# A change to a kernel

A Trainium2 kernel in raw Bass. Each change is traced through the code before it is run; then its result is given, and at the end why.

## The inputs

From the reference program:

~~~python
D_MODEL = 2048
BATCH = 1
SEQ = 256
DEPTH = 1
DEC_BATCH = 8
DEC_SEQ = 4
PAST_LEN = 2048
PAGE_SIZE = 128
D_MIX = D_MODEL
D_RG = D_MIX // 2
D_SC = D_MIX - D_RG
RG_HEADS = 16
RG_HEAD_DIM = D_RG // RG_HEADS
RG_CONV_W = 4
RG_C = 8.0
SC_GROUPS = 16
SC_CONV_W = 3
D_IN = 2 * D_RG + 3 * D_SC
N_MEM = 256
XA_HEADS = 4
XA_HEAD_DIM = D_MODEL // XA_HEADS
N_GROUPS = 4
EXPERTS_PER_GROUP = 4
N_EXPERTS = N_GROUPS * EXPERTS_PER_GROUP
TOP_K = 2
D_FF = D_MODEL // 4
EPS = 1e-6
kernel_name = "hymba_rglru_shortconv_memxattn_hmoe_step"
~~~

The reference program's inputs, by name, type and shape:

~~~text
x_prompt: float32 [1, 256, 2048]
x_sample: float32 [8, 4, 2048]
state_rglru_h: float32 [1, 8, 1024]
state_rglru_conv: float32 [1, 8, 3, 1024]
state_sconv: float32 [1, 8, 2, 1024]
cache_mem_k: float32 [1, 8, 256, 4, 512]
cache_mem_v: float32 [1, 8, 256, 4, 512]
mem_prompt: float32 [1, 256, 2048]
norm_mix: float32 [1, 2048]
w_in: float32 [1, 2048, 5120]
rg_conv_w: float32 [1, 4, 1024]
rg_conv_b: float32 [1, 1024]
rg_w_a: float32 [1, 16, 64, 64]
rg_b_a: float32 [1, 1024]
rg_w_x: float32 [1, 16, 64, 64]
rg_b_x: float32 [1, 1024]
rg_lambda: float32 [1, 1024]
sc_conv_w: float32 [1, 3, 1024]
norm_rg_out: float32 [1, 1024]
norm_sc_out: float32 [1, 1024]
w_out: float32 [1, 2048, 2048]
norm_xattn: float32 [1, 2048]
norm_mem: float32 [1, 2048]
xa_w_q: float32 [1, 2048, 2048]
xa_w_k: float32 [1, 2048, 2048]
xa_w_v: float32 [1, 2048, 2048]
xa_w_o: float32 [1, 2048, 2048]
norm_moe: float32 [1, 2048]
router_group_w: float32 [1, 2048, 4]
router_group_b: float32 [1, 4]
router_expert_w: float32 [1, 2048, 16]
router_expert_b: float32 [1, 16]
expert_w_gate: float32 [1, 16, 2048, 512]
expert_w_up: float32 [1, 16, 2048, 512]
expert_w_down: float32 [1, 16, 512, 2048]
norm_final: float32 [2048]
~~~

## The kernel

This version passes the check below. Parts that the changes do not touch are left out, as marked.

~~~python
import math
from contextlib import ExitStack
import numpy as np
import concourse.bass as bass
from concourse import mybir
ALU = mybir.AluOpType
ACT = mybir.ActivationFunctionType
AX = mybir.AxisListType
F32 = mybir.dt.float32
I32 = mybir.dt.int32
P = 128
D = 2048
DB = D // P
TP = 256
NB, ST = 8, 4
T = TP + NB * ST
RG = D // 2
GB = RG // P
CW, SW = 4, 3
NM = 256
NH = 4
HB = DB // NH
NG, EG = 4, 4
NE = NG * EG
TOP_K = 2
FF = D // 4
EPS = 1e-6
RG_C = 8.0
SCALE = 1.0 / math.sqrt(D // NH)
XP = TP + NB * (CW - 1 + ST) + CW - 1
XO = XP - (CW - 1)
UP = TP + NB * (SW - 1 + ST) + SW - 1
UO = UP - (SW - 1)
SLOTS = 8
TW = 512
KT = 4
RAW = 4
TH = T // 2
C = 64
NJ = 2 * -(-((TOP_K * T + NE * (C - 1)) // C) // 2)
NOWHERE = 1000
# ... lines 42 to 48 left out
NROWS = _r
S_CONV, S_H, S_SC = 0, (1 + NB) * (CW - 1), (1 + NB) * CW
NSTATE = S_SC + (1 + NB) * (SW - 1)
PE_EVENTS, MOE_SLOTS = 7, 12
NX = NJ - NE
# ... lines 54 to 76 left out
SUMS, _s = {}, 0
for _n, _c in (("w_in", 16), ("w_mid", 8), ("w_last", 16), ("w_k", 16), ("w_v", 16), ("w_out", 16), ("w_q", 16), ("w_o", 16)):
    SUMS[_n] = _s
    _s += _c
HREADY = {"w_in": 0, "w_mid": 0, "w_last": 0, "w_out": 1, "w_q": 2, "w_o": 3, "moe": 4, "final": 5}
ATTENTION_SLOTS = (7, 0, 1, 2, 4, 5, 3, 6)
class Count:
    def __init__(self, sem):
        self.sem, self.n, self.i, self.per = sem, 0, None, 0
    def tick(self, ins, by=1):
        ins.then_inc(self.sem, by)
        self.n += by
        return ins
    def value(self, n=None):
        n = self.n if n is None else n
        return n if self.i is None else n + self.i * self.per
    def enter(self, i, per):
        self.i, self.per, self.start = i, per, self.n
    def leave_dynamic(self, times):
        assert self.n - self.start == self.per, (self.n - self.start, self.per)
        self.n, self.i = self.start, times
    def leave(self, times):
        assert self.n - self.start == self.per, (self.n - self.start, self.per)
        self.n = self.start + times * self.per
        self.i = None
def build(nc, a, o):
    ctx = ExitStack()
    with ctx:
        def sb(name, shape, dt=F32):
            return ctx.enter_context(nc.sbuf_tensor(name, shape, dt))
        def sem(name):
            return ctx.enter_context(nc.semaphore(name))
# ... lines 109 to 132 left out
        A = sb("A", [P, 17088])
        def cut(at, *shape):
            n = math.prod(shape)
            v = A[:, at:at + n]
            if len(shape) == 2:
                v = v.rearrange("p (a b) -> p a b", b=shape[1])
            if len(shape) == 3:
                v = v.rearrange("p (a b c) -> p a b c", b=shape[1], c=shape[2])
            return v, at + n
# ... lines 142 to 150 left out
        HG = GB // 2
# ... lines 152 to 190 left out
        A = A_all
# ... lines 192 to 199 left out
        before, at = cut(at, P)
        before_rep, at = cut(at, P)
        place_iota, at = cut(at, 2, C)
        assert at <= 17088
        h_rep = xe
        y_nat = ring[:, 0:3, :]
        moe_slots = [ring[:, 7, :]] + [more_slots[:, n, :] for n in range(3)]
        moe_slots.append(kv_stage[:, :, :, :].rearrange("p a b c -> p (a b c)"))
        moe_slots += [ring[:, n, :] for n in (0, 1, 4, 2, 5, 3, 6)]
        halves = lambda x: x.rearrange("p (j k) n -> p j k n", j=3)
        mem_sums, h_sums_out, h_sums_q, h_sums_o = map(halves, (mem_sums, h_sums_out, h_sums_q, h_sums_o))
        states_nat = kv_stage[:, :, :, :].rearrange("p a b c -> p (a b c)")[:, 0:RG]
        ps = ctx.enter_context(nc.psum_tensor("ps", [P, 8, 512], F32))
        ring_loaded = [sem(f"ring_loaded{s}") for s in range(SLOTS)]
        tile_used = sem("tile_used")
        unit_done = sem("unit_done")
        half_free = [sem("half0_free"), sem("half1_free")]
        x_loaded, mem_loaded, pack_loaded, wbd_loaded, wr_loaded = map(
            sem, ("x_loaded", "mem_loaded", "pack_loaded", "wbd_loaded", "wr_loaded"))
        consts_set, wbd_zeroed, wr_zeroed = map(sem, ("consts_set", "wbd_zeroed", "wr_zeroed"))
        partial_ready = sem("partial_ready")
        dve_step, pool_step = sem("dve_step"), sem("pool_step")
        squares_ready = sem("squares_ready")
        mem_sq_ready = sem("mem_sq_ready")
        h_ready = sem("h_ready")
        weights_summed, first_pair_done = sem("weights_summed"), sem("first_pair_done")
        combined, memory_combined, mem_summed = sem("combined"), sem("memory_combined"), sem("mem_summed")
        root_ready = sem("root_ready")
        m_ready, xc_ready, pads_ready = sem("m_ready"), sem("xc_ready"), sem("pads_ready")
        lam_in, lam_exp = sem("lam_in"), sem("lam_exp")
        clamp_ready, exp_ready, mult_in_ready, mult_ready, scanned = map(
            sem, ("clamp_ready", "exp_ready", "mult_in_ready", "mult_ready", "scanned"))
        kv_stored = [sem("kv_stored0"), sem("kv_stored1")]
        states_ready, states_stored = sem("states_ready"), sem("states_stored")
        max_ready, probs_scaled = sem("max_ready"), sem("probs_scaled")
        gate_in, gate_exp, mask_ready, jobs_ready = map(sem, ("gate_in", "gate_exp", "mask_ready", "jobs_ready"))
        pick_ready, silu_ready = sem("pick_ready"), sem("silu_ready")
        y_stored = sem("y_stored")
        moe_loaded = [sem(f"moe_loaded{n}") for n in range(MOE_SLOTS)]
        h_rep_ready = sem("h_rep_ready")
        place_out, act_out, product_out, low_banks_out, high_banks_out = map(
            sem, ("place_out", "act_out", "product_out", "low_banks_out", "high_banks_out"))
        def G(n, w=4):
            return gt[:, :, 4 * n:4 * n + w]
        def gates_unit(h, n):
            return UNIT[("gates", "gates_b")[h]] + n
        def gain(name, b):
            return vec[:, b % GB, ROWS[name] + b // GB:ROWS[name] + b // GB + 1]
        def plus(n, i, per):
            return n if i is None else n + i * per
        def start_unit(pe, u, i=None, per=0):
            if u >= 2:
                pe.wait_ge(half_free[u % 2], plus(2 * (u // 2), i, per))
        def read_out(eng, u, i=None, per=0):
            eng.wait_ge(half_free[u % 2], plus(2 * (u // 2) + 2, i, per))
        def after_event(eng, e, i=None, per=0):
            eng.wait_ge(unit_done, plus(e + 1, i, per))
        def after_tile(eng, t, i=None, per=0):
            eng.wait_ge(tile_used, plus(t + 1, i, per))
        def bank(u, b):
            return ps[:, 4 * (u % 2) + b, :]
        def half(u, n=T, banks=4):
            return ps[:, 4 * (u % 2):4 * (u % 2) + banks, 0:n]
        def from_banks(u, n=P):
            return ps[:, 4 * (u % 2):4 * (u % 2) + 4, :].rearrange("p b (k n) -> p b k n", k=4)[:, :, :, 0:n]
        def quads(x):
            return x.rearrange("p (b k) n -> p b k n", k=4)
        def wait_tile(pe, t, i=None, per=8):
            pe.wait_ge(ring_loaded[t % SLOTS], plus(16 * (t // SLOTS + 1), i, 16 * per // SLOTS))
        def tile_of(t):
            return ring[:, t % RAW, :].rearrange("p (k n) -> p k n", k=KT)
        def summed(name, j):
            return weight_sums[:, (SUMS[name] + j) % RAW, :].rearrange("p (s n) -> p s n", s=3)
        def quarter_blocks(t):
            w = tile_of(t).rearrange("p (kp kk) (mp mm n) -> p kk mm kp mp n", kk=2, mp=2, mm=2)
            return [[w[:, kk, mm] for kk in range(2)] for mm in range(2)]
        def half_blocks(t):
            w = tile_of(t).rearrange("p (kp kk) (nn n) -> p kk nn kp n", kk=2, nn=2)
            return [[w[:, kk, nn] for nn in range(2)] for kk in range(2)]
        def attention_tile(t):
            return ring[:, ATTENTION_SLOTS[(t - TILE["keys_0"]) % SLOTS], :]
        def one(u, x, n):
            return ps[:, 4 * (u % 2) + x // 512, x % 512:x % 512 + n]
        def group_unit(name, g, mp):
            return UNIT[name] + 2 * g + mp
        def after_combined(eng, name, g, mp):
            eng.wait_ge(combined, 2 * (GROUP[name] + g) + mp + 1)
        def moe_tile(m):
            return moe_slots[m % MOE_SLOTS]
        def wait_moe_tile(pe, m, i=None):
            pe.wait_ge(moe_loaded[m % MOE_SLOTS], plus(16 * (m // MOE_SLOTS + 1), i, 32))
        def sample_cols(x, lead, per):
            return x.rearrange("p (b t) -> p b t", t=lead + ST)[:, :, lead + ST - per:]
        def tiles_of(w):
            return w.rearrange("(g k p) m -> g p k m", k=KT, p=P)
        w_in, w_out, w_q, w_k, w_v, w_o = (tiles_of(a[n][0]) for n in (
            "w_in", "w_out", "xa_w_q", "xa_w_k", "xa_w_v", "xa_w_o"))
        e_gate = a["expert_w_gate"][0].rearrange("e (p g k) f -> e g p k f", k=KT, p=P)
        e_up = a["expert_w_up"][0].rearrange("e (p g k) f -> e g p k f", k=KT, p=P)
# ... lines 299 to 303 left out
        def _(sp):
# ... lines 305 to 326 left out
            def load_tile(t, dst, src, i=None, per=8):
                if t >= SLOTS:
                    v = t - SLOTS + 1
                    sp.wait_ge(tile_used, v if i is None else v + i * per)
                sp.dma_start(dst, src).then_inc(ring_loaded[t % SLOTS], 16)
            def load_matrix(name, w, pairs, free=None):
# ... lines 333 to 351 left out
            def attention_load(t, src):
                n = t - TILE["keys_0"]
                first = TILE["keys_0"] - RAW + 1
                if n >= SLOTS:
                    sp.wait_ge(tile_used, t - SLOTS + 1)
                else:
                    sp.wait_ge(tile_used, (TILE["w_k"], first, first + 1, first + 2, first + 2, first + 2, first + 3,
                                           first + 3)[n])
                sp.dma_start(attention_tile(t), src).then_inc(ring_loaded[t % SLOTS], 16)
            def cache_tiles(t, n, j):
                for c in range(2):
                    attention_load(t + c, cache[n][j, c])
            def prompt_tiles(t, n):
                for c in range(2):
                    attention_load(t + c, mem_out[n][:, c, :])
# ... lines 367 to 383 left out
            def moe_load(m, src, i=None):
                if m >= MOE_SLOTS:
                    sp.wait_ge(tile_used, plus(TILE["moe"] + m - MOE_SLOTS + 1, i, 24))
                elif m < 5:
                    sp.wait_ge(tile_used, TILE["w_o"])
                    if m == 4:
                        sp.wait_ge(states_stored, 16 * 6)
                else:
                    sp.wait_ge(tile_used, TILE["moe"] - RAW + 1 + (0, 1, 1, 2, 2, 3, 3)[m - 5])
                sp.dma_start(moe_tile(m), src).then_inc(moe_loaded[m % MOE_SLOTS], 16)
            def branch_tiles(e, m, tiles, i=None):
                for j in tiles:
                    src = (e_gate, e_up)[j % 2][bass.ds(e, 1), j // 2].rearrange("o p k f -> (o p) (k f)")
                    moe_load(m + j, src, i)
            def down_tiles(experts, m, i=None):
                for j in range(8):
                    moe_load(m + j, e_down[bass.ds(experts[j % 2], 1), :, j // 2].rearrange("o p m -> (o p) m"), i)
# ... lines 401 to 403 left out
            def expert(g):
                return sp.value_load(expert_of[0:1, bass.ds(g, 1)], min_val=0, max_val=NE - 1)
# ... lines 406 to 424 left out
        def _(pool):
# ... lines 426 to 443 left out
            def sum_tile(name, j, i=None):
                t = TILE[name] + j
                if SUMS[name] + j >= RAW or i is not None:
                    pool.wait_ge(tile_used, plus(t - RAW + 1, i, 8))
                wait_tile(pool, t, i)
                tt = nc.gpsimd.tensor_tensor
                if name in ("w_k", "w_v"):
# ... lines 451 to 456 left out
                    pool.wait_ge(pool_step, step.value())
                    tt(t4, b21, t2, ALU.subtract).then_inc(weights_summed, 1)
                else:
                    (a11, a12), (a21, a22) = quarter_blocks(t)
# ... lines 461 to 466 left out
                    pool.wait_ge(pool_step, step.value())
                    tt(s4, a12, s2, ALU.subtract).then_inc(weights_summed, 1)
            def sum_matrix(name, pairs, first=0):
                with pool.Fori(first, pairs) as i:
                    step.enter(i, 16)
                    step.n -= first * 16
                    for j in range(8):
                        sum_tile(name, j, i)
                    step.n += first * 16
                    step.leave(pairs - first)
            for j in range(8):
                sum_tile("w_in", j)
            sum_matrix("w_in", 5, 1)
            for name in ("w_k", "w_v"):
                sum_matrix(name, 2)
            pool.wait_ge(tile_used, TILE["keys_0"])
# ... lines 483 to 492 left out
        def _(pe):
            mm = nc.tensor.matmul
            def turn(u, src_of, rows, blocks=DB):
                start_unit(pe, u)
                for b in range(blocks):
                    t = nc.tensor.transpose(bank(u, b // 4)[:, b % 4 * P:b % 4 * P + rows], src_of(b),
                                            ident[0:rows, 0:rows])
                t.then_inc(unit_done, 1)
            pe.wait_ge(consts_set, 6)
            pe.wait_ge(x_loaded, 32)
            for c in range(3):
                rows = P if c < 2 else NB * ST
                turn(UNIT["x"] + c, lambda b: x_nat[0:rows, c, b * P:(b + 1) * P], rows)
            pe.wait_ge(mem_loaded, 16)
# ... lines 507 to 510 left out
            def stat(name, parts, squares, partial, i=None, per=0, groups=True):
                u = UNIT[name]
                start_unit(pe, u, i, per)
                for b, (w, sq, blocks, n) in enumerate(parts):
                    for k in blocks:
                        if groups and k % 4 == 0:
                            pe.wait_ge(squares, partial[0] + k // 4 + 1)
                        elif k == 0:
# ... lines 519 to 529 left out
            def project(name, pairs, sums):
                with pe.Fori(0, pairs) as i:
                    for cg in range(2):
                        u = UNIT[name] + 2 * cg
                        for g in range(4):
                            j = 4 * cg + g
                            t = TILE[name] + j
                            wait_tile(pe, t, i)
                            pe.wait_ge(h_ready, 4 * HREADY[name] + g + 1)
                            (a11, a12), (s3, a22) = quarter_blocks(t)
                            s1, s2, s4 = (summed(name, j)[:, n, :].rearrange("p (kp mp n) -> p kp mp n", kp=2, mp=2)
                                          for n in range(3))
                            for mp in range(2):
                                if g == 0:
                                    start_unit(pe, u + mp, i, 4)
                                def product(x, w, rhs, kp, first):
                                    return mm(one(u + mp, x, TH), w[:, kp, mp, :], rhs, start=(first and g == 0 and kp == 0),
                                              stop=(g == 3 and kp == 1), skip_group_check=True)
                                for kp in range(2):
                                    k = KT * g + 2 * kp
                                    product(288, a11, hT[:, k, 0:TH], kp, True)
                                    product(0, a12, hT[:, k + 1, 0:TH], kp, False)
                                    product(512, a22, sums[:, 2, k // 2, :], kp, True)
                                if mp == 0:
                                    pe.wait_ge(weights_summed, plus(SUMS[name] + j + 1, i, 8))
                                for kp in range(2):
                                    k = KT * g + 2 * kp
                                    product(144, s4, hT[:, k + 1, TH:T], kp, False)
                                    product(800, s3, hT[:, k, TH:T], kp, False)
                                    product(1024, s2, sums[:, 1, k // 2, :], kp, True)
                                    m = product(656, s1, sums[:, 0, k // 2, :], kp, False)
                                if g == 3 and mp == 0:
                                    m.then_inc(first_pair_done, 1)
                            m.then_inc(tile_used, 1)
            def gates(h):
                for n in range(2):
                    u = gates_unit(h, n)
                    start_unit(pe, u)
                    for b in range(HG):
                        m = mm(bank(u, b)[:, 0:XO], wbd[:, n, HG * h + b, :], xc[:, HG * h + b, :], start=True, stop=True)
                    m.then_inc(unit_done, 1)
            project("w_in", 2, h_sums_in)
            pe.wait_ge(wbd_loaded, 16 * 4)
            pe.wait_ge(xc_ready, 1)
            gates(0)
            project("w_mid", 1, h_sums_in)
            gates(1)
            project("w_last", 2, h_sums_in)
            def project_memory(name):
                with pe.Fori(0, 2) as i:
                    for cg in range(2):
                        u = UNIT[name] + cg
                        start_unit(pe, u, i, 2)
                        for g in range(4):
# ... lines 584 to 589 left out
                            def product(x, own, w, kp, first):
                                return mm(one(u, x, TW // 2), own, w[:, kp, :], start=(first and g == 0 and kp == 0),
                                          stop=(g == 3 and kp == 1), skip_group_check=True)
                            for kp in range(2):
                                k = KT * g + 2 * kp
                                product(1280, mT[:, k, 0:P], b11, kp, True)
                                product(0, mT[:, k + 1, 0:P], b21, kp, True)
                                product(256, mem_sums[:, 2, k // 2, :], b22, kp, False)
                            pe.wait_ge(weights_summed, plus(SUMS[name] + j + 1, i, 8))
                            for kp in range(2):
                                k = KT * g + 2 * kp
# ... lines 601 to 606 left out
            stat("mix_stat", [(mean_g, sq_mix, range(GB), T), (mean_g, sq_mix, range(GB, DB), T)], squares_ready, (2, 3, 0),
                 groups=False)
            project_memory("w_v")
            u = UNIT["states"]
            start_unit(pe, u)
# ... lines 612 to 614 left out
            t.then_inc(unit_done, 1)
            project("w_out", 2, h_sums_out)
            stat("xattn_stat", [(mean_d, sq_res, range(DB), T)], squares_ready, (2, 4, 0))
            project("w_q", 2, h_sums_q)
            def keys(u, t, i=None):
                start_unit(pe, u, i, 10)
                wait_tile(pe, t, i)
                for b in range(DB):
                    m = nc.tensor.transpose(bank(u, b // 4)[:, b % 4 * P:(b % 4 + 1) * P],
                                            attention_tile(t)[:, b * P:(b + 1) * P], ident[:, :])
                m.then_inc(tile_used, 1)
            def sequence_pair(u, t, j, i=None):
                for s in range(2):
# ... lines 628 to 634 left out
                    start_unit(pe, u + 2, i, 10)
                    pe.wait_ge(probs_scaled, j + s + 1 if i is None else i * 2 + (s + 1))
                    for c in range(2):
                        m = nc.tensor.transpose(bank(u + 2, 0)[:, c * P:(c + 1) * P], pr[:, 0, c * P:(c + 1) * P], ident[:, :])
# ... lines 639 to 683 left out
            for hf in range(2):
                start_unit(pe, u + 4 + hf)
                for b8 in range(8):
                    b = 8 * hf + b8
                    for c in range(2):
                        m = mm(bank(u + 4 + hf, b8 // 2)[:, b8 % 2 * TP:(b8 % 2 + 1) * TP],
                               attention_tile(t + 2 + c)[:, b * P:(b + 1) * P],
                               pT[:, c, TP * (b // HB):TP * (b // HB + 1)], start=(c == 0), stop=(c == 1))
                m.then_inc(*((tile_used, 2) if hf else (unit_done, 1)))
            project("w_o", 2, h_sums_o)
            stat("moe_stat", [(mean_d, sq_res, range(DB), T)], squares_ready, (6, 5, 0))
# ... lines 695 to 733 left out
            def gather(blocks):
                for b in blocks:
                    for c in range(2):
                        mm(ps[:, b // 4, b % 4 * P:(b % 4 + 1) * P], h_tok[:, c, b * P:(b + 1) * P], pick[:, c, :],
                           start=(b % 4 == 0 and c == 0), stop=False, skip_group_check=True)
            def gather_samples():
                for j in range(4):
                    for r in range(4):
                        own = slice(32 * r, 32 * r + NB * ST)
                        m = mm(ps[:, r, j * P:(j + 1) * P], h_sam[own, j * P:(j + 1) * P], pick[own, 2, :],
                               start=False, stop=True, skip_group_check=True)
                m.then_inc(unit_done, 1)
            ACT_BANK, BRANCH_BANK, GATE_BANK, SPREAD_BANK = 4, 5, 6, 7
            def branch(s, t, i):
                for g in range(4):
                    wait_moe_tile(pe, t + 2 * g, i)
                    wait_moe_tile(pe, t + 2 * g + 1, i)
                    for k in range(KT):
                        b = KT * g + k
                        for n in range(2):
                            m = mm(ps[C * n:C * n + C, BRANCH_BANK, :], xe[:, b, C * s:C * s + C],
                                   moe_tile(t + 2 * g + n).rearrange("p (k n) -> p k n", k=KT)[:, k, :],
                                   start=(b == 0), stop=(b == DB - 1))
                    m.then_inc(tile_used, 2)
            def place():
                for c in range(3):
                    n = own_rows[c]
                    mm(ps[:, GATE_BANK, 0:2], pick[0:n, c, :], job_gate[0:n, c, :], start=(c == 0), stop=(c == 2))
                for c in range(3):
                    n = own_rows[c]
                    nc.tensor.transpose(ps[:, SPREAD_BANK, c * P:c * P + n], pick[0:n, c, :], ident[0:n, 0:n])
            def turn_act():
                for k in range(KT):
                    m = mm(ps[:, ACT_BANK, k * C:(k + 1) * C], act_nat[0:C, k * P:(k + 1) * P], ident[0:C, 0:C],
                           start=True, stop=True)
                m.then_inc(unit_done, 1)
            def scatter_bank(q):
                return 4 * ((q + 1) % 2)
            def pair(i, last):
                place()
                pe.wait_ge(product_out, plus(1, i, 2))
                turn_act()
                branch(1, 8, i)
                if not last:
                    pe.wait_ge(pick_ready, plus(2, i, 1))
                    pe.wait_ge(low_banks_out, plus(2, i, 4))
                    gather(range(0, 6))
                pe.wait_ge(product_out, plus(2, i, 2))
                pe.wait_ge(act_out, plus(1, i, 2))
                turn_act()
                if not last:
                    gather(range(6, 10))
                pe.wait_ge(act_out, plus(2, i, 2))
                pe.wait_ge(place_out, plus(1, i, 1))
                for k in range(KT):
                    for s in range(2):
# ... lines 790 to 798 left out
                for q in range(4):
                    if q % 2 == 0:
                        pe.wait_ge(high_banks_out, plus(2 + q // 2, i, 4))
                    else:
                        pe.wait_ge(low_banks_out, plus((2 if last else 4) + q // 2, i, 4))
                    for b in range(4):
                        j = 4 * q + b
# ... lines 806 to 808 left out
                if not last:
                    pe.wait_ge(high_banks_out, plus(4, i, 4))
                    branch(0, 24, i)
            for c in range(3):
# ... lines 813 to 823 left out
            pair(n_loops, True)
            pe.wait_ge(low_banks_out, plus(4, n_loops, 4))
            pe.wait_ge(high_banks_out, plus(4, n_loops, 4))
            stat("final_stat", [(mean_d, hT, range(DB), T)], squares_ready, (10, 6, 0))
            for c in range(3):
# ... lines 829 to 838 left out
        def _(act):
# ... lines 840 to 856 left out
            def root(name, dst, src, i=None):
                after_event(act, EVENT[name] + 1, i, PE_EVENTS)
                fn(dst, src, ACT.Sqrt, bias=consts[:, 0:1]).then_inc(half_free[UNIT[name] % 2], 2)
            root("x_stat", rstd[:, 0, :], bank(UNIT["x_stat"], 2)[:, 0:T])
            root("mem_stat", rstd[:, 1, 0:NM], bank(UNIT["mem_stat"], 2)[:, 0:NM])
            def to_padded(dst, name, g, lead):
                for mp in range(2):
                    u = group_unit(name, g, mp)
                    own = dst[:, 4 * (g % 2) + 2 * mp:4 * (g % 2) + 2 * mp + 2]
                    after_combined(act, name, g, mp)
                    copy(own[:, :, lead:lead + TP], half(u, TP, 2)).then_inc(half_free[u % 2], 1)
                    for b in range(2):
                        m = copy(sample_cols(own[:, b, lead + TP:], lead, ST),
                                 bank(u, b)[:, TP:T].rearrange("p (b t) -> p b t", t=ST))
                    m.then_inc(half_free[u % 2], 1)
            def from_pairs(name, g, dst, func):
                for mp in range(2):
                    u = group_unit(name, g, mp)
                    after_combined(act, name, g, mp)
                    b = (4 * g + 2 * mp) % dst.shape[1]
                    fn(dst[:, b:b + 2, :], half(u, T, 2), func).then_inc(half_free[u % 2], 2)
            def gates(h):
                for n, (dst, bias) in enumerate(((gr, "rg_b_a"), (gi, "rg_b_x"))):
                    u = gates_unit(h, n)
                    after_event(act, EVENT["gates"] + 2 * h + n)
                    for b in range(HG):
                        c = ROWS[bias]
                        m = fn(dst[:, b, :], bank(u, b)[:, 0:XO], ACT.Sigmoid, bias=vec[:, HG * h + b, c:c + 1])
                    m.then_inc(half_free[u % 2], 2)
                act.wait_ge(clamp_ready, h + 1)
                fn(gE[:, :, :], gE[:, :, :], ACT.Exp).then_inc(exp_ready, 1)
            def gates_root(h):
                act.wait_ge(mult_in_ready, h + 1)
                fn(gr[:, :, :], gr[:, :, :], ACT.Sqrt, scale=-1.0).then_inc(mult_ready, 1)
# ... lines 891 to 925 left out
            def out_rows(name, r0, n):
                dst = o[name][0]
                if len(dst.shape) == 3:
                    dst = dst.rearrange("b r c -> (b r) c")
                act.dma_start(dst, states_nat[r0:r0 + n, :]).then_inc(states_stored, 16)
# ... lines 931 to 936 left out
            def squares(first, dst):
                for g in range(4):
                    for mp in range(2):
                        read_out(act, first + 2 * g + mp)
                    fn(dst[:, 4 * g:4 * g + 4, :], xT[:, 4 * g:4 * g + 4, :], ACT.Square).then_inc(squares_ready, 1)
# ... lines 942 to 945 left out
            def keys(u, c, t, i=None):
                after_tile(act, t, i, 8)
                copy(kT[:, 0:GB, c * P:(c + 1) * P].rearrange("p (b k) n -> p b k n", k=4), from_banks(u)[:, 0:2]
                     ).then_inc(half_free[u % 2], 1)
            def sequence_pair(u, t, j, i=None):
                for s in range(2):
                    act.wait_ge(max_ready, j + s + 1 if i is None else i * 2 + (s + 1))
                    fn(pr[:, 0, :], bank(u, 0)[:, 0:NM], ACT.Exp, bias=st[:, 1, 0:1], scale=SCALE,
                       accum_out=st[:, 2, 0:1]).then_inc(half_free[u % 2], 2)
                    keys(u + 1, 0, t, i)
                    keys(u + 3, 1, t + 1, i)
                    u, t = u + 5, t + 4
# ... lines 958 to 992 left out
            def lower(dst, first):
                return dst.rearrange("p (a b) -> p a b", a=4)[:, 0:2, :], ps[:, first:first + 2, :]
            def picked(e, i):
                after_event(act, e, i, PE_EVENTS)
                copy(*lower(xe[:, :, :].rearrange("p b c -> p (b c)"), 0)).then_inc(low_banks_out, 1)
            def gate_branch(t, i):
                after_tile(act, TILE["moe"] + t + 7, i, 24)
                fn(silu[0:C, :], ps[0:C, 5, :], ACT.Silu).then_inc(silu_ready, 1)
            def pair(i, last):
# ... lines 1002 to 1007 left out
                after_tile(act, TILE["moe"] + 16 + 7, i, 24)
                act.wait_ge(place_out, plus(1, i, 1))
                dst, src = lower(y_pair, 4)
                fn(dst, src, ACT.Copy, scale=place_gate[:, 0:1]).then_inc(high_banks_out, 1)
# ... lines 1012 to 1019 left out
            for g in range(4):
                act.wait_ge((high_banks_out, low_banks_out)[g % 2], plus(3 + g // 2, n_loops, 4))
                fn(hT[:, 4 * g:4 * g + 4, :], xT[:, 4 * g:4 * g + 4, :], ACT.Square).then_inc(squares_ready, 1)
            root("final_stat", rstd[:, 0, :], bank(UNIT["final_stat"], 2)[:, 0:T], n_loops)
# ... lines 1024 to 1030 left out
        def _(dve):
# ... lines 1032 to 1034 left out
            def then(ins):
                step.tick(ins)
                dve.wait_ge(dve_step, step.value())
# ... lines 1038 to 1047 left out
            def partial(name, count, banks, at=0, n=T, i=None):
                u = UNIT[name]
                after_event(dve, EVENT[name], i, PE_EVENTS)
                v.tensor_copy(rstd[:, at:at + banks, 0:n], half(u, n, banks)).then_inc(partial_ready, 1)
            def h_sums(sums, g):
                b = hT[:, 4 * g:4 * g + 4, :].rearrange("p (kp kk) (nn n) -> p kk nn kp n", kk=2, nn=2)
                (b11, b12), (b21, b22) = [[b[:, kk, nn] for nn in range(2)] for kk in range(2)]
                t1, t2, t4 = (sums[:, n, 2 * g:2 * g + 2, :] for n in range(3))
                then(tt(t1, b12, b11, ALU.subtract))
                tt(b12, b22, b12, ALU.subtract)
                then(tt(t2, b22, t1, ALU.subtract))
                tt(t4, b21, t2, ALU.subtract).then_inc(h_ready, 1)
            def memory_sums(g):
                a = mT[:, 4 * g:4 * g + 4, :].rearrange("p (kp kk) (mm n) -> p kk mm kp n", kk=2, mm=2)
                a11, a12, a21, a22 = a[:, 0, 0], a[:, 1, 0], a[:, 0, 1], a[:, 1, 1]
                s1, s2, s4 = (mem_sums[:, n, 2 * g:2 * g + 2, :] for n in range(3))
                then(tt(s1, a21, a22, ALU.add))
                tt(a21, a11, a21, ALU.subtract)
                then(tt(s2, s1, a11, ALU.subtract))
                tt(s4, a12, s2, ALU.subtract).then_inc(mem_summed, 1)
            def combine(u, n, ready, tmp, a, b, c, d, e, g):
                flat = ps[:, 4 * (u % 2):4 * (u % 2) + 4, :].rearrange("p a b -> p (a b)")
                one = lambda x: flat[:, x:x + n]
                two = lambda x: flat[:, x:x + 2 * n].rearrange("p (s n) -> p s n", s=2)
                both = lambda x: x.unsqueeze(1).broadcast_to([P, 2, n])
                then(v.tensor_copy(tmp[:, 0, :], one(c)))
                step.tick(tt(tmp[:, 1, :], one(g), tmp[:, 0, :], ALU.add))
                tt(one(a), one(a), tmp[:, 0, :], ALU.add)
                dve.wait_ge(dve_step, step.value())
                then(tt(tmp[:, 2:4, :], two(e), both(tmp[:, 1, :]), ALU.add))
                tt(two(d), two(d), both(tmp[:, 3, :]), ALU.add)
                tt(one(b), one(b), tmp[:, 2, :], ALU.add).then_inc(ready, 1)
            def combine_pair(name, g, mp):
                if mp:
                    after_tile(dve, TILE[name] + 4 * g + 3)
                else:
                    dve.wait_ge(first_pair_done, GROUP[name] + g + 1)
                combine(group_unit(name, g, mp), TH, combined, pair_sums, 0, 144, 288, 512, 656, 1024)
            def combine_group(name, g):
                for mp in range(2):
                    combine_pair(name, g, mp)
            def combine_memory(name, g):
                after_tile(dve, TILE[name] + 4 * g + 3)
                combine(UNIT[name] + g, TW // 2, memory_combined, mem_pair_sums, 0, 256, 1280, 512, 768, 1536)
# ... lines 1092 to 1116 left out
            S = [small[:, n, :] for n in range(8)]
# ... lines 1118 to 1157 left out
            def recurrence_gates(h):
                read_out(dve, gates_unit(h, 0))
                read_out(dve, gates_unit(h, 1))
                for b in range(HG):
                    m = ts(gr[:, b, :], gr[:, b, :], small[:, 6, HG * h + b:HG * h + b + 1], None, ALU.mult)
                then(m)
                ts(gE[:, :, :], gr[:, :, :], -0.5, None, ALU.min).then_inc(clamp_ready, 1)
                then(ts(gr[:, :, :], gr[:, :, :], -0.5, None, ALU.max))
                then(ts(ge[:, :, :], gr[:, :, :], 1.0 / math.factorial(8), None, ALU.mult))
                for n in range(7, 0, -1):
                    then(stt(out=ge[:, :, :], in0=ge[:, :, :], scalar=1.0 / math.factorial(n), in1=gr[:, :, :],
                             op0=ALU.add, op1=ALU.mult))
            def recurrence_scan(h):
                dve.wait_ge(exp_ready, h + 1)
                then(stt(out=ge[:, :, :], in0=gE[:, :, :], scalar=consts[:, 2:3], in1=ge[:, :, :],
                         op0=ALU.subtract, op1=ALU.add))
                stt(out=gr[:, :, :], in0=ge[:, :, :], scalar=2.0, in1=ge[:, :, :], op0=ALU.add, op1=ALU.mult
                    ).then_inc(mult_in_ready, 1)
# ... lines 1176 to 1226 left out
                tt(hT[:, b, TP:T].rearrange("p (b t) -> p b t", t=ST), sample_cols(xc[:, b, TP:], CW - 1, ST),
                   gelu[:, b, TP:T].rearrange("p (b t) -> p b t", t=ST), ALU.mult)
            then(conv(uc, usc, UO, "sc_conv_w", SW, None))
            combine_memory("w_k", 0)
            tt(hT[:, GB:DB, 0:TP], uc[:, :, 0:TP], scb[:, :, 0:TP], ALU.mult)
            for b in range(GB):
                m = tt(hT[:, GB + b, TP:T].rearrange("p (b t) -> p b t", t=ST), sample_cols(uc[:, b, TP:], SW - 1, ST),
                       scb[:, b, TP:T].rearrange("p (b t) -> p b t", t=ST), ALU.mult)
            then(m)
            combine_memory("w_k", 1)
            tt(sq_mix[:, :, :], hT[:, :, :], hT[:, :, :], ALU.mult).then_inc(squares_ready, 1)
            combine_memory("w_k", 2)
            combine_memory("w_k", 3)
            partial("mix_stat", 3, 2)
            read_out(dve, UNIT["mix_stat"])
            then(v.reciprocal(rstd[:, :, :], rstd[:, :, :]))
            for n, name in enumerate(("norm_rg_out", "norm_sc_out")):
                for b in range(GB):
                    x = hT[:, GB * n + b, :]
                    m = stt(out=x, in0=x, scalar=vec[:, b, ROWS[name]:ROWS[name] + 1], in1=rstd[:, n, :],
                            op0=ALU.mult, op1=ALU.mult)
                    if b % 4 == 3:
                        then(m)
                        h_sums(h_sums_out, 2 * n + b // 4)
            for g in range(4):
                combine_memory("w_v", g)
            def weight_sums_of(name, tiles):
                for j in tiles:
                    t = TILE[name] + j
                    dve.wait_ge(tile_used, t - RAW + 1)
                    wait_tile(dve, t)
                    (a11, a12), (a21, a22) = quarter_blocks(t)
                    s1, s2, s4 = (summed(name, j)[:, n, :].rearrange("p (kp mp n) -> p kp mp n", kp=2, mp=2)
                                  for n in range(3))
                    then(tt(s1, a21, a22, ALU.add))
                    tt(a21, a11, a21, ALU.subtract)
                    then(tt(s2, s1, a11, ALU.subtract))
                    tt(s4, a12, s2, ALU.subtract).then_inc(weights_summed, 1)
            def tiles_before(g):
                return range(4 * g + 2 if g else 0, min(4 * g + 6, 16))
            def add_residual(name):
                for g in range(4):
                    weight_sums_of(name, tiles_before(g))
                    for mp in range(2):
                        u = group_unit(name, g, mp)
                        combine_pair(name, g, mp)
                        dve.wait_ge(combined, 2 * (GROUP[name] + g) + mp + 1)
                        x = xT[:, 4 * g + 2 * mp:4 * g + 2 * mp + 2, :]
                        tt(x, x, half(u, T, 2), ALU.add).then_inc(half_free[u % 2], 2)
            add_residual("w_out")
            partial("xattn_stat", 4, 1)
            apply_norm("norm_xattn", UNIT["xattn_stat"], xT, hT, range(DB), rstd[:, 0, :], T, h_ready, sums=h_sums_q)
            dve.wait_ge(consts_set, 8)
            v.tensor_reduce(seq_mask[:, :], seq_select[:, :].rearrange("p (h j) -> p j h", h=NH), AX.X, ALU.add)
            for g in range(4):
                weight_sums_of("w_q", tiles_before(g))
                combine_group("w_q", g)
            then(v.memset(o_nat[:, :], 0.0))
            def keys(u, c, t, i=None):
                after_tile(dve, t, i, 8)
                v.tensor_copy(kT[:, GB:DB, c * P:(c + 1) * P].rearrange("p (b k) n -> p b k n", k=4),
                              from_banks(u)[:, 2:4]).then_inc(half_free[u % 2], 1)
            def sequence_pair(u, t, e, j, i=None):
                for s in range(2):
                    after_event(dve, e, i, 4)
                    then(v.tensor_reduce(st[:, 0, 0:1], bank(u, 0)[:, 0:NM], AX.X, ALU.max))
                    ts(st[:, 1, 0:1], st[:, 0, 0:1], -SCALE, None, ALU.mult).then_inc(max_ready, 1)
                    read_out(dve, u, i, 10)
                    then(v.reciprocal(st[:, 3, 0:1], st[:, 2, 0:1]))
                    of_seq = seq_mask[:, j + s:j + s + 1] if i is None else seq_mask[:, bass.ds(i * 2 + s, 1)]
                    then(tt(st[:, 3, 0:1], st[:, 3, 0:1], of_seq, ALU.mult))
                    ts(pr[:, 0, :], pr[:, 0, :], st[:, 3, 0:1], None, ALU.mult).then_inc(probs_scaled, 1)
# ... lines 1299 to 1311 left out
                step.leave(NB // 2 - 1)
            sequence_pair(UNIT["sample"] + 5 * (NB - 2), TILE["attention"] + 4 * (NB - 2), EVENT["sample"] + 2 * (NB - 2),
                          NB - 2)
            u, e = UNIT["prompt"], EVENT["prompt"]
            for c in range(2):
                after_event(dve, e + c)
                own = slice(NH * c, NH * c + NH)
                then(v.tensor_reduce(st[:, 0, own].rearrange("p (a b) -> p a b", a=2),
                                     half(u + c, 512, 2).rearrange("p b (two n) -> p b two n", two=2), AX.X, ALU.max))
                ts(st[:, 1, own], st[:, 0, own], -SCALE, None, ALU.mult).then_inc(max_ready, 1)
                read_out(dve, u + c)
                then(v.reciprocal(st[:, 3, own], st[:, 2, own]))
                tt(pr[:, own, :], pr[:, own, :], st[:, 3, own].unsqueeze(2).broadcast_to([P, NH, NM]), ALU.mult
                   ).then_inc(probs_scaled, 1)
            after_event(dve, e + 2)
            v.tensor_copy(oT[:, :, TP:T].rearrange("p (h b) n -> p b h n", h=NH),
                          bank(u + 2, 0).rearrange("p (b h n) -> p b h n", b=HB, h=NH)).then_inc(half_free[u % 2], 2)
            for c in range(2):
                after_event(dve, e + 3 + c)
                for mc in range(2):
                    m = v.tensor_copy(pT[:, mc, :].rearrange("p (h n) -> p h n", h=NH)[:, :, c * P:(c + 1) * P],
                                      bank(u + 3 + c, mc).rearrange("p (h n) -> p h n", h=NH))
                m.then_inc(half_free[(u + 3 + c) % 2], 2)
            read_out(dve, u + 2)
            u, e = u + 1, e + 3
            for hf in range(2):
                if hf:
                    after_tile(dve, TILE["prompt_v"] + 1)
                else:
                    after_event(dve, e + 2)
                v.tensor_copy(oT[:, 8 * hf:8 * hf + 8, 0:TP].rearrange("p (b two) n -> p b two n", two=2),
                              half(u + 4 + hf, 512).rearrange("p b (two n) -> p b two n", two=2)
                              ).then_inc(half_free[(u + 4 + hf) % 2], 2)
                read_out(dve, u + 4 + hf)
                for g in range(2):
                    h_sums(h_sums_o, 2 * hf + g)
            add_residual("w_o")
            partial("moe_stat", 5, 1)
            apply_norm("norm_moe", UNIT["moe_stat"], xT, hT, range(DB), rstd[:, 0, :], T, h_ready)
            def over(x, n):
                return x.broadcast_to([P, 3, n])
            def first_max(x, top, onehot, tmp):
                then(v.tensor_reduce(top, x, AX.X, ALU.max))
                then(tt(tmp, x, over(top, 4), ALU.is_equal))
                then(tt(tmp, tmp, w4.unsqueeze(1).broadcast_to([P, 3, 4]), ALU.mult))
                then(v.tensor_reduce(G(15, 1), tmp, AX.X, ALU.max))
                then(tt(onehot, tmp, over(G(15, 1), 4), ALU.is_equal))
            for n in range(4):
                m = v.memset(w4[:, n:n + 1], 4.0 - n)
# ... lines 1361 to 1375 left out
            first_max(lg[:, :, 0:NG], G(0, 1), G(1), G(2))
            tt(G(3), lg[:, :, 0:NG], over(G(0, 1), 4), ALU.subtract).then_inc(gate_in, 1)
            by_expert = gt[:, :, 4 * 5:4 * 9].rearrange("p c (g j) -> p c g j", g=NG)
            for c in range(3):
# ... lines 1380 to 1387 left out
            first_max(G(12), G(13, 1), G(14), G(2))
            tt(G(16, 1), G(13, 1), G(10, 1), ALU.subtract).then_inc(gate_in, 1)
            dve.wait_ge(gate_exp, 2)
            then(tt(G(2), G(11), G(14), ALU.add))
# ... lines 1392 to 1454 left out
            def upper(dst, first):
                return dst.rearrange("p (a b) -> p a b", a=4)[:, 2:4, :], ps[:, first + 2:first + 4, :]
            def picked(e, i):
                after_event(dve, e, i, PE_EVENTS)
                v.tensor_copy(*upper(xe[:, :, :].rearrange("p b c -> p (b c)"), 0)).then_inc(low_banks_out, 1)
            def turned_act(s, e, i):
                after_event(dve, e, i, PE_EVENTS)
                v.tensor_copy(actT[:, s, :, :].rearrange("p k c -> p (k c)"), ps[:, 4, 0:KT * C]).then_inc(act_out, 1)
            def product(t, n, i):
                after_tile(dve, TILE["moe"] + t + 7, i, 24)
                dve.wait_ge(silu_ready, plus(n, i, 2))
                tt(act_nat[0:C, :], silu[0:C, :], ps[C:2 * C, 5, :], ALU.mult).then_inc(product_out, 1)
            def pair(i, last):
# ... lines 1468 to 1473 left out
                after_tile(dve, TILE["moe"] + 16 + 7, i, 24)
                dve.wait_ge(place_out, plus(1, i, 1))
                dst, src = upper(y_pair, 4)
                ts(dst, src, place_gate[:, 0:1], None, ALU.mult).then_inc(high_banks_out, 1)
# ... lines 1478 to 1504 left out
_INS = ['x_prompt', 'x_sample', 'state_rglru_h', 'state_rglru_conv', 'state_sconv', 'cache_mem_k', 'cache_mem_v',
# ... lines 1506 to 1509 left out
_OUTS = [('y_prompt', (1, TP, D)), ('y_sample', (NB, ST, D)), ('p_h', (1, 1, RG)), ('p_conv', (1, 1, CW - 1, RG)),
         ('p_sc', (1, 1, SW - 1, RG)), ('p_mem_k', (1, 1, NM, NH, D // NH)), ('p_mem_v', (1, 1, NM, NH, D // NH)),
         ('s_h', (1, NB, RG)), ('s_conv', (1, NB, CW - 1, RG)), ('s_sc', (1, NB, SW - 1, RG))]
def kernel(**inputs):
# ... lines 1514 to 1519 left out
    for name in _INS:
        x = _np.ascontiguousarray(inputs[name])
        arrays[f"in_{name}"] = x
        a[name] = nc.dram_tensor(f"in_{name}", x.shape, _mybir.dt.from_np(x.dtype), kind="ExternalInput").ap()
    for name, shape in _OUTS:
        o[name] = nc.dram_tensor(f"out_{name}", shape, _mybir.dt.float32, kind="ExternalOutput").ap()
# ... lines 1526 to 1529 left out
~~~

## The check

Each version is built for the chip and then run in the instruction-level simulator with its race detector on. The run must end, and the outputs must be finite and agree with the reference within bounds. A version can fail by a data race, a semaphore race, a deadlock, NaN or inf, wrong values, a read of memory that it has not written, or a refusal by the build. The simulator fills memory that was never written with NaN and refuses most reads of bytes that still belong to an earlier tile.

## Change 1, to the kernel above

~~~diff
--- before.py
+++ after.py
@@ -1248,7 +1248,7 @@
                     if b % 4 == 3:
                         then(m)
                         h_sums(h_sums_out, 2 * n + b // 4)
-            for g in range(4):
+            for g in range(3):
                 combine_memory("w_v", g)
             def weight_sums_of(name, tiles):
                 for j in tiles:
@@ -1263,10 +1263,14 @@
                     then(tt(s2, s1, a11, ALU.subtract))
                     tt(s4, a12, s2, ALU.subtract).then_inc(weights_summed, 1)
             def tiles_before(g):
-                return range(4 * g + 2 if g else 0, min(4 * g + 6, 16))
+                return range(4 * g + 2, min(4 * g + 6, 16))
+            weight_sums_of("w_out", range(2))
+            combine_memory("w_v", 3)
             def add_residual(name):
                 for g in range(4):
                     weight_sums_of(name, tiles_before(g))
+                    if g == 3 and name == "w_out":
+                        weight_sums_of("w_q", range(2))
                     for mp in range(2):
                         u = group_unit(name, g, mp)
                         combine_pair(name, g, mp)
@@ -1333,6 +1337,7 @@
                                       bank(u + 3 + c, mc).rearrange("p (h n) -> p h n", h=NH))
                 m.then_inc(half_free[(u + 3 + c) % 2], 2)
             read_out(dve, u + 2)
+            weight_sums_of("w_o", range(2))
             u, e = u + 1, e + 3
             for hf in range(2):
                 if hf:
~~~

### Trace

1. The diff, hunk by hunk.
- `combine_memory("w_v", g)` runs for g = 0..2 instead of 0..3.
- `tiles_before(0)` becomes 2..5 instead of 0..5. `weight_sums_of("w_out", range(2))` then runs ahead of the moved `combine_memory("w_v", 3)`. These touch ring slots 0 and 1, `weight_sums`, `weights_summed` and `dve_step`.
- In `add_residual("w_out")` at g = 3, w_q tiles 0 and 1 are summed.
- w_o tiles 0 and 1 are summed after `read_out(dve, u + 2)` in the prompt part.

2. Coverage. For w_out, tiles 0,1 come early, then 2..5, 6..9, 10..13, 14,15. w_q has 0,1 from w_out's g = 3, then 2..15. w_o has 0,1 from the prompt part, then 2..15. Each tile is summed once, and in `SUMS` order: 72.., 88.., 104... This closes by count.

3. Deadlock at w_q 0,1? Their waits need w_out tiles 12 and 13 used. Those need sums 12 and 13, which `tiles_before(2)` = 10..13 made. They also need the halves that DVE freed at g = 2, through `half_free[u % 2], 2`. Both precede the new call, so there is no cycle.

4. Deadlock at w_o 0,1? The `tile_used` values are TILE["w_o"] - 3 and - 2, which are the two prompt key tiles if the four prompt tiles come just before w_o. The load of w_o tile 1 may also need the slot of a prompt value tile, released by `(tile_used, 2)` at hf = 1. PE's two value units need the halves of the two pT units, which DVE released before `read_out(dve, u + 2)`. PE can finish hf = 1 with no further DVE work, so DVE is not waited on. The guards in `load_matrix` are left out.

5. Data in the early sums. Sum slot (72 + 0) % 4 = 0 last held w_v tile 12 (68 % 4 = 0), and `dve.wait_ge(tile_used, t - RAW + 1)` waits for that tile's use. Tile 1 likewise waits for w_v tile 13. Operands are the same SBUF views as before, and `then` orders t1 before t2 and t2 before t4. Where `weight_sums` lies is left out.

6. Does combine 3 still find its data? `after_tile(dve, TILE["w_v"] + 15)` moved with it. PE needs only the half of w_v unit 1 to start unit 3, and combine 1 is already done. The w_out sums need only w_v tiles 12 and 13. No cycle here.

7. Who increments `weights_summed`, and in what order? Pool does so in `sum_tile` for w_in, w_k and w_v, up to SUMS["w_out"] = 0+16+8+16+16+16 = 72. DVE does so from w_out on. PE waits for w_v tile j with `plus(SUMS[name] + j + 1, i, 8)`: tile 12 needs 69, tile 13 needs 70, tile 14 needs 71, tile 15 needs 72.
Before the change, DVE's first increment followed `after_tile(dve, TILE["w_v"] + 15)`. PE marks that tile used only after the wait for 72, so every Pool increment was in.

8. After the change, DVE has passed `combine_memory("w_v", 2)` (tile 11 used) and then waits for w_v tile 12 used plus the load of w_out tile 0. Tile 12 used proves only 69 increments. Pool's increment for tile 13 needs w_v tile 9 used and tile 13 loaded, and nothing printed makes DVE wait for it. The engines are unsynchronized except through semaphores, as the Trainium skill's overview states. DVE's increment for w_out tile 0 can therefore be the 70th, and PE's wait for 70 can pass with Pool's sums of w_v tile 13 unfinished. The same holds further on: w_out tile 1 needs w_v tile 13 used, and its increment can help meet the waits for 71 and 72 ahead of Pool's tiles 14 and 15.

9. Could the load wait supply the order? `wait_tile(dve, t)` watches `ring_loaded`, which the SP load increments. The printed `load_tile` waits on `tile_used` only, and PE increments that. A guard in `load_matrix` for slot 0 would concern w_v tile 12, but its lines are left out. DVE's own `dve_step` says nothing about Pool. The suspicion stands.

10. Consequence. One semaphore now has two producers with no order between their increments, while PE waits on exact tile counts. If Pool runs ahead, the values come out right, but the wait can still be met by different increments. If Pool lags, PE may also read `weight_sums` while Pool writes it, a data race that follows from the same passed wait.

11. Weighing. The w_q and w_o insertions close by steps 3 and 4. The w_out insertion before the last w_v combine breaks the hand-over of `weights_summed` from Pool to DVE. The ambiguous wait comes first and does not depend on timing, while the data race needs a lagging Pool. The forecast is a semaphore race on `weights_summed` around values 70 to 72.

Verdict before the run: it fails with a semaphore race (chance of passing: 12 in 100).

### Result

The version failed with a semaphore race.

~~~text
SemaphoreRace: DVE (I-5907) increments semaphore 126:weights_summed from 72 to 73 and is not ordered after PE (I-2742)'s wait for it >= 70, which can be met by Pool (I-1397) (incremented it to 70) and also by this update: on hardware the wait may pass after either.
~~~

## Trying a fix

Step 8 found it: PE's wait for 70 counts Pool's sum of w_v tile 13, and DVE's update from 72 to 73 is w_out tile 0. A repair can place DVE's first increment after Pool's last, the 72nd; a wait before `weight_sums_of("w_out", range(2))` does that.

~~~diff
--- before.py
+++ after.py
@@ -1265,4 +1265,5 @@
             def tiles_before(g):
                 return range(4 * g + 2, min(4 * g + 6, 16))
+            dve.wait_ge(weights_summed, SUMS["w_out"])
             weight_sums_of("w_out", range(2))
             combine_memory("w_v", 3)
~~~

DVE's increments now follow all 72 of Pool's, so they also follow the ones that PE's waits for 70 to 72 count. The new wait could deadlock only if Pool needed DVE: Pool's last sum needs w_v tile 11 used, which `combine_memory("w_v", 2)` already proved, and tile 15 loaded. The remaining risk is a second fault at the w_o sums, where the load guards and the place of `weight_sums` are left out. Chance of passing: 83 in 100.

The patched version passed the check.

The run confirms that with DVE's wait for 72 the early sums finish and pass; the patched version was not run on a chip. The argument against a deadlock of the new wait rested partly on left-out lines, in `sum_tile` and in `load_matrix`; the pass bears it out. The patch cures the fault. It gives up any overlap of DVE's first `w_out` sum with Pool's sums of the last `w_v` tiles; only the increment had to wait. The forecast's concern about the `w_o` sums did not materialize, but no run tested that hunk alone.

## Why change 1 failed

For a wait for at least a count, an increment that the wait did not count is safe if it is ordered after the wait, or after the increments that the wait counted. The message applies this rule. Before the change, `combine_memory("w_v", 3)` gave the first order through its `after_tile`; the patch gives the second. A run on a chip could go wrong: with Pool at 69, DVE's early increment lets PE read the tile 13 sums before Pool has written them (not run).

The trace in hindsight. The forecast was right. Step 8 decided it: "Tile 12 used proves only 69 increments". Step 7's total of 72 recounts correctly; its account of the old protection rests on where the left-out part of `project_memory` marks a tile used. The result bears out step 9's doubt: no load guard supplies the order. The patched version also supports steps 3, 4 and 6, which found no deadlock in the early sums; step 4 rested on an assumed tile order and on left-out `load_matrix` guards, step 6 partly on the left-out `project_memory`. Step 5 gives wrong names: in `weight_sums_of` the sums are `s1`, `s2` and `s4`, not t1, t2 and t4; the order it states holds. The lagging-Pool data race of step 10 has the same cause and goes with DVE's wait for Pool's last sum.

To carry over. When work is moved earlier across a hand-over where two engines increment one counting semaphore in turn, check that its increments still follow either the consumer's last wait on the first engine's counts or the increments which that wait counted, not just the wait that frees the reused slot.
